# A change to a kernel

A Trainium2 kernel in Tile. Each change is traced through the code before it is run; then its result is given, and at the end why.

## The reference

~~~python
import numpy as np
def setup_inputs():
    batch, m, k, n = 16, 512, 1024, 768
    return {
        "input": np.random.randn(batch, m, k).astype(np.float32),
        "grad_output": np.random.randn(batch, m, n).astype(np.float32),
    }
def reference(input: np.ndarray, grad_output: np.ndarray) -> np.ndarray:
    grad_weight = np.einsum('bmk,bmn->kn', input, grad_output)
    return grad_weight.astype(np.float32)
import numpy as _np_drawn
_drawn = setup_inputs
def setup_inputs():
    _np_drawn.random.seed(62786533)
    return _drawn()
~~~

## The kernel

This version passes the check below.

~~~python
from contextlib import ExitStack
import concourse.bass as bass
import concourse.tile as tile
from concourse import bass_utils, mybir
from concourse._compat import with_exitstack
P = 128
NA = 512
SQ = 32
ORDER = (
    "A1! B1 N1 B2! N2 A2 N3! A3 B3 A4! B5 N5 B6! N7 A6 N8! A9! B10 N9 B12! N12! A12! "
    "B15 AB17! n17! AB26! n26! AB41! n41! AB47 A50! B50! N64!"
).split()
WARMUP = [512] * 9 + [128] * 4
XBUFS = 42
@with_exitstack
def kernel_body(
    ctx: ExitStack,
    tc: tile.TileContext,
    input: bass.AP,
    grad_output: bass.AP,
    out: bass.AP,
):
    nc = tc.nc
    bf16 = mybir.dt.bfloat16
    f32 = mybir.dt.float32
    B, M, K = input.shape
    _, _, N = grad_output.shape
    S = B * M // P
    KS = K // P
    NB = N - NA
    NT = NB // P
    KH = K // NA
    X = input.rearrange("b m k -> (b m) k")
    G = grad_output.rearrange("b m n -> (b m) n")
    OUT = out.rearrange("(ks p) n -> p ks n", p=P)
    head = ctx.enter_context(tc.tile_pool(name="head", bufs=1))
    xg = ctx.enter_context(tc.tile_pool(name="xg", bufs=XBUFS))
    accp = ctx.enter_context(tc.tile_pool(name="accp", bufs=1))
    psum = ctx.enter_context(tc.tile_pool(name="psum", bufs=1, space=bass.MemoryType.PSUM))
    acc = accp.tile([P, KS, NA], f32, name="acc")
    acct = accp.tile([P, NT, K], f32, name="acct")
    turned = accp.tile([P, K // SQ, SQ, NT], f32, name="turned")
    xs = [None] * S
    gwide = [None] * S
    gnarrow = [None] * S
    E = mybir.EngineType
    ctx.enter_context(tc.manual_schedule(engines={E.PE, E.DVE, E.Activation}))
    xf = head.tile([P, K], f32, name="xf")
    nc.sync.dma_start(out=xf[0 : P // 2], in_=X[0 : P // 2, :])
    nc.scalar.dma_start(out=xf[P // 2 : P], in_=X[P // 2 : P, :])
    ones = nc.const_aps.tensor(1.0, (P, P), bf16)
    wps = psum.tile([P, NA], f32, name="bank7")
    for i, cols in enumerate(WARMUP):
        nc.tensor.matmul(
            wps[:, 0:cols],
            ones,
            nc.const_aps.tensor(1.0, (P, cols), bf16),
            start=True,
            stop=True,
        )
    for s in range(S):
        gt = xg.tile([P, N], bf16, name="gt")
        nc.gpsimd.dma_start(out=gt, in_=G[s * P : (s + 1) * P, :])
        gwide[s] = gt[:, 0:NA]
        gnarrow[s] = gt[:, NA:N]
        if s > 0:
            xs[s] = xg.tile([P, K], bf16, name="xt")
            nc.gpsimd.dma_start(out=xs[s], in_=X[s * P : (s + 1) * P, :])
    xs[0] = head.tile([P, K], bf16, name="x0")
    for c in range(0, K, 512):
        nc.vector.tensor_copy(out=xs[0][:, c : c + 256], in_=xf[:, c : c + 256])
        nc.scalar.copy(out=xs[0][:, c + 256 : c + 512], in_=xf[:, c + 256 : c + 512])
    def add_out(dst, src):
        nc.vector.tensor_add(out=dst, in0=src, in1=dst)
    def copy_out(dst, src, i):
        if i % 2 == 0:
            nc.vector.tensor_copy(out=dst, in_=src)
        else:
            nc.scalar.copy(out=dst, in_=src)
    def wide_mm(bank, k, s, start, stop, c0=0, c1=NA):
        nc.tensor.matmul(
            bank, xs[s][:, k * P : (k + 1) * P], gwide[s][:, c0:c1], start=start, stop=stop
        )
    def narrow_mm(bank, t, h, s, start, stop):
        nc.tensor.matmul(
            bank,
            gnarrow[s].rearrange("p (r t) -> p t r", t=NT)[:, t],
            xs[s][:, h * NA : (h + 1) * NA],
            start=start,
            stop=stop,
        )
    class Part:
        def __init__(self, matmul, groups, dst):
            self.matmul = matmul
            self.groups = groups
            self.dst = dst
            self.done = 0
            self.first = True
            self.banks = {}
    wide_dst = lambda k: acc[:, k, :]
    narrow_dst = lambda t, h: acct[:, t, h * NA : (h + 1) * NA]
    parts = {
        "A": Part(wide_mm, [(k,) for k in range(KS // 2)], wide_dst),
        "B": Part(wide_mm, [(k,) for k in range(KS // 2, KS)], wide_dst),
        "N": Part(narrow_mm, [(t, h) for h in range(KH) for t in range(NT)], narrow_dst),
    }
    free = [f"bank{i}" for i in range(8)]
    def open_bank(part, i):
        name = free.pop(0)
        part.banks[i] = (name, psum.tile([P, NA], f32, name=name))
    def add_slice(part, i, s, first, last):
        group = part.groups[i]
        name, bank = part.banks[i]
        part.matmul(bank, *group, s, first, last)
        if not last:
            return
        dst = part.dst(*group)
        if part.first:
            copy_out(dst, bank, i)
        else:
            add_out(dst, bank)
        if part is parts["N"] and s == S - 1:
            t, h = group
            hb = NA // SQ
            nc.vector.transpose(
                out=turned[:, h * hb : (h + 1) * hb, :, t],
                in_=dst.rearrange("p (b r) -> p b r", r=SQ),
            )
        free.append(name)
        del part.banks[i]
        if not part.banks:
            part.first = False
    def slice_by_slice(names, upto, close):
        while any(parts[n].done < upto for n in names):
            for n in names:
                part = parts[n]
                s = part.done
                if s == upto:
                    continue
                part.done += 1
                first = not part.banks
                for i in range(len(part.groups)):
                    if first:
                        open_bank(part, i)
                for i in range(len(part.groups)):
                    add_slice(part, i, s, first, close and s == upto - 1)
    def bank_by_bank(part, upto):
        first = part.done
        part.done = upto
        for i in range(len(part.groups)):
            open_bank(part, i)
            for s in range(first, upto):
                add_slice(part, i, s, s == first, s == upto - 1)
    for step in ORDER:
        close = step.endswith("!")
        names = step.rstrip("!").rstrip("0123456789")
        upto = int(step.rstrip("!").lstrip("ABNn"))
        if names.islower():
            bank_by_bank(parts[names.upper()], upto)
        else:
            slice_by_slice(names, upto, close)
    rows_of = out.rearrange("(b r) n -> r b n", r=SQ)
    for a in range(P // SQ):
        c = NA + a * NT * SQ
        nc.scalar.dma_start(
            out=rows_of[:, :, c : c + NT * SQ],
            in_=turned[a * SQ : (a + 1) * SQ].rearrange("p b r t -> p b (r t)"),
        )
    for k in range(KS):
        slices = range(parts["A" if k < KS // 2 else "B"].done, S)
        pieces = [(0, NA)] if k < KS - 1 else [(0, 384), (384, NA)]
        for c0, c1 in pieces:
            name = free.pop(0)
            bank = psum.tile([P, NA], f32, name=name)[:, 0 : c1 - c0]
            for s in slices:
                wide_mm(bank, k, s, s == slices[0], s == slices[-1], c0, c1)
            add_out(acc[:, k, c0:c1], bank)
            free.append(name)
            W = P if k == 0 else NB if k < KS - 1 else c1 - c0
            for c in range(c0, c1, W):
                nc.sync.dma_start(out=OUT[:, k, c : c + W], in_=acc[:, k, c : c + W])
_INS = ['input', 'grad_output']
_OUTS = [((1024, 768), 'float32')]
def kernel(**inputs):
    import numpy as _np
    import concourse.bacc as _bacc
    import concourse.tile as _tile
    from concourse import mybir as _mybir
    from concourse.bass_utils import run_bass_kernel_spmd as _run
    nc = _bacc.Bacc("TRN2", target_bir_lowering=False, num_devices=1)
    arrays, args = {}, []
    for name in _INS:
        a = _np.ascontiguousarray(inputs[name])
        if a.dtype.kind in "iu":
            a = a.astype(_np.int64)
        arrays[f"in_{name}_dram"] = a
        args.append(nc.dram_tensor(f"in_{name}_dram", a.shape, _mybir.dt.from_np(a.dtype), kind="ExternalInput").ap())
    for i, (shape, dtype) in enumerate(_OUTS):
        dt = _mybir.dt.from_np(_np.dtype(dtype))
        args.append(nc.dram_tensor(f"out_{i}_dram", shape, dt, kind="ExternalOutput").ap())
    with _tile.TileContext(nc) as tc:
        kernel_body(tc, *args)
    r = _run(nc, [arrays], core_ids=[0])
    got = tuple(r.results[0][f"out_{i}_dram"] for i in range(len(_OUTS)))
    return got[0]
~~~

## The check

Each version is built for the chip and then run in the instruction-level simulator with its race detector on. The run must end, and the outputs must be finite and agree with the reference within bounds. A version can fail by a data race, a semaphore race, a deadlock, NaN or inf, wrong values, a read of memory that it has not written, or a refusal by the build. The simulator fills memory that was never written with NaN and refuses most reads of bytes that still belong to an earlier tile. Tile gives a tile its slot at its first write; tiles of one tag take their slots in the order in which the code first writes them, while other ready work may be reordered; a deadlock over slots is found when the kernel is built. The race detector takes semaphore waits and drains, with what follows from them, as order. Queue order serves between TensorE's matmuls and transposes, except in the row-tile case below; on another engine it does not order a compute instruction's write after an earlier compute instruction's read, whatever the distance. It also counts as data races, when nothing orders them, two engines on one PSUM bank and 32-partition quadrant, reads included; two matmuls from different row tiles of one tiling mode into one bank and quadrant; and two Pool instructions in which different Q7 cores both read or both write the same 16 partitions, the cores being counted from each operand's start partition. A wait on an engine's compute instruction covers its earlier compute instructions. Most reads of SBUF or PSUM bytes last written under another tensor's name are refused, padding included.

## Change 1, to the kernel above

~~~diff
--- before.py
+++ after.py
@@ -10,7 +10,7 @@
     "A1! B1 N1 B2! N2 A2 N3! A3 B3 A4! B5 N5 B6! N7 A6 N8! A9! B10 N9 B12! N12! A12! "
     "B15 AB17! n17! AB26! n26! AB41! n41! AB47 A50! B50! N64!"
 ).split()
-WARMUP = [512] * 9 + [128] * 4
+WARMUP = [512] * 9 + [128] * 3
 XBUFS = 42
 @with_exitstack
 def kernel_body(
@@ -45,9 +45,12 @@
     gnarrow = [None] * S
     E = mybir.EngineType
     ctx.enter_context(tc.manual_schedule(engines={E.PE, E.DVE, E.Activation}))
-    xf = head.tile([P, K], f32, name="xf")
-    nc.sync.dma_start(out=xf[0 : P // 2], in_=X[0 : P // 2, :])
-    nc.scalar.dma_start(out=xf[P // 2 : P], in_=X[P // 2 : P, :])
+    xf = [head.tile([P, K], f32, name=f"xf{s}") for s in range(2)]
+    gf = head.tile([P, NA], f32, name="gf")
+    nc.sync.dma_start(out=gf, in_=G[0:P, 0:NA])
+    nc.scalar.dma_start(out=xf[0][:, 0:NA], in_=X[0:P, 0:NA])
+    nc.sync.dma_start(out=xf[1][:, NA:K], in_=X[P : 2 * P, NA:K])
+    nc.scalar.dma_start(out=xf[0][:, NA:K], in_=X[0:P, NA:K])
     ones = nc.const_aps.tensor(1.0, (P, P), bf16)
     wps = psum.tile([P, NA], f32, name="bank7")
     for i, cols in enumerate(WARMUP):
@@ -60,16 +63,24 @@
         )
     for s in range(S):
         gt = xg.tile([P, N], bf16, name="gt")
-        nc.gpsimd.dma_start(out=gt, in_=G[s * P : (s + 1) * P, :])
+        xs[s] = xg.tile([P, K], bf16, name="xt")
         gwide[s] = gt[:, 0:NA]
         gnarrow[s] = gt[:, NA:N]
+        g0 = NA if s == 0 else 0
+        nc.gpsimd.dma_start(out=gt[:, g0:N], in_=G[s * P : (s + 1) * P, g0:N])
         if s > 0:
-            xs[s] = xg.tile([P, K], bf16, name="xt")
-            nc.gpsimd.dma_start(out=xs[s], in_=X[s * P : (s + 1) * P, :])
-    xs[0] = head.tile([P, K], bf16, name="x0")
-    for c in range(0, K, 512):
-        nc.vector.tensor_copy(out=xs[0][:, c : c + 256], in_=xf[:, c : c + 256])
-        nc.scalar.copy(out=xs[0][:, c + 256 : c + 512], in_=xf[:, c + 256 : c + 512])
+            x1 = NA if s == 1 else K
+            nc.gpsimd.dma_start(out=xs[s][:, 0:x1], in_=X[s * P : (s + 1) * P, 0:x1])
+    def round_by(engine, dst, src, c0, c1):
+        copy = nc.vector.tensor_copy if engine == "DVE" else nc.scalar.copy
+        copy(out=dst[:, c0:c1], in_=src[:, c0:c1])
+    round_by("DVE", gwide[0], gf, 0, 304)
+    round_by("ACT", gwide[0], gf, 304, NA)
+    for k in range(0, KS // 2, 2):
+        round_by("DVE", xs[0], xf[0], k * P, (k + 1) * P)
+        round_by("ACT", xs[0], xf[0], (k + 1) * P, (k + 2) * P)
+    round_by("DVE", xs[0], xf[0], NA, 6 * P)
+    round_by("ACT", xs[0], xf[0], 6 * P, K)
     def add_out(dst, src):
         nc.vector.tensor_add(out=dst, in0=src, in1=dst)
     def copy_out(dst, src, i):
@@ -102,7 +113,7 @@
     parts = {
         "A": Part(wide_mm, [(k,) for k in range(KS // 2)], wide_dst),
         "B": Part(wide_mm, [(k,) for k in range(KS // 2, KS)], wide_dst),
-        "N": Part(narrow_mm, [(t, h) for h in range(KH) for t in range(NT)], narrow_dst),
+        "N": Part(narrow_mm, [(t, h) for h in reversed(range(KH)) for t in range(NT)], narrow_dst),
     }
     free = [f"bank{i}" for i in range(8)]
     def open_bank(part, i):
@@ -151,7 +162,10 @@
             open_bank(part, i)
             for s in range(first, upto):
                 add_slice(part, i, s, s == first, s == upto - 1)
-    for step in ORDER:
+    for i, step in enumerate(ORDER):
+        if i == 1:
+            round_by("DVE", xs[1], xf[1], NA, 6 * P)
+            round_by("ACT", xs[1], xf[1], 6 * P, K)
         close = step.endswith("!")
         names = step.rstrip("!").rstrip("0123456789")
         upto = int(step.rstrip("!").lstrip("ABNn"))
@@ -168,7 +182,7 @@
         )
     for k in range(KS):
         slices = range(parts["A" if k < KS // 2 else "B"].done, S)
-        pieces = [(0, NA)] if k < KS - 1 else [(0, 384), (384, NA)]
+        pieces = [(0, NA)] if k < KS - 1 else [(0, 256), (256, 384), (384, NA)]
         for c0, c1 in pieces:
             name = free.pop(0)
             bank = psum.tile([P, NA], f32, name=name)[:, 0 : c1 - c0]
@@ -176,7 +190,7 @@
                 wide_mm(bank, k, s, s == slices[0], s == slices[-1], c0, c1)
             add_out(acc[:, k, c0:c1], bank)
             free.append(name)
-            W = P if k == 0 else NB if k < KS - 1 else c1 - c0
+            W = NB if k < 6 else c1 - c0
             for c in range(c0, c1, W):
                 nc.sync.dma_start(out=OUT[:, k, c : c + W], in_=acc[:, k, c : c + W])
 _INS = ['input', 'grad_output']
~~~

### Trace

1. The hunks in order.
- `WARMUP` loses one 128-column matmul into `wps` (tag `bank7`).
- `xf` becomes two fp32 tiles `xf0`, `xf1`; new `gf` [128, 512]; four HWDGE loads.
- `xs[0]` moves from `head` to pool `xg`, tag `xt`. Slice 0 of `gt` loads columns 512:768 only, slice 1 of `xt` columns 0:512 only. `round_by` copies fill `gwide[0]` and `xs[0]` after the load loop.
- The `N` groups run with h reversed.
- At ORDER index 1, copies fill `xs[1][:, 512:1024]`.
- Last k is cut into three pieces.
- Store width `W` changes.

2. Sizes: S = 64, KS = 8, NB = 256, NT = 2, KH = 2, XBUFS = 42. Nothing reads the result of the dropped warm-up matmul, and each remaining one has `start=True, stop=True`. `wps` is never read.

3. Who writes each byte of slice 0? `gf` is loaded whole from `G[0:P, 0:NA]`; copies 0:304 and 304:512 fill `gwide[0]`, and the DMA with `g0 = NA` fills 512:768. `xf[0]` gets 0:512 and 512:1024 from two DMAs. `range(0, KS // 2, 2)` gives k = 0, 2: copies 0:128, 128:256, 256:384, 384:512, then 512:768 and 768:1024. All 1024 columns are covered.

4. Slice 1: the DMA writes `xs[1][:, 0:512]` from rows 128:256. `xf[1]` is written only in 512:1024 and read only in 512:768 and 768:1024. Is `xs[1][:, 512:]` read before those copies? Step `A1!` reads slice 0 only; the copies are traced before `B1`, and `B2!` is the first reader. The test `if i == 1` closes this.

5. Legality: the four new loads are fp32 to fp32, so no cast falls on SP or ACT; the Trainium skill, DMA: Bandwidth & Descriptors, keeps casts to the GpSimd queue, where the bf16 loads stay. The copies are SBUF to SBUF on VectorE and ScalarE, one input each, element aligned (column 304 is byte 608). Neighbouring DVE and ACT copies write disjoint columns.

6. Space per partition. `xg`: 42 × (1536 + 2048) = 150,528 B. `accp`: 16,384 + 8,192 + 8,192 = 32,768 B. `head` grows from 6,144 to 4,096 + 4,096 + 2,048 = 10,240 B. Total 193,536 B against about 212,992 B usable; 19 KiB is spare.

7. Slots of tag `gt`: 64 tiles, 42 slots. Tile 0 is first written by `dma_start(out=gt[:, g0:N]` at s = 0, ahead of the other 63, so it holds a slot when the later copies fill 0:512. Tile 42 takes that slot once slice 0 has been read. The first-write order is 0, 1, …, 63.

8. Slots of tag `xt`: `xs[s] = xg.tile([P, K], bf16, name="xt")` now runs for s = 0 too, so 64 tiles share 42 slots. The DMA sits under `if s > 0:`. The first write of `xs[0]` is `round_by("DVE", xs[0], xf[0], k * P, (k + 1) * P)`, which stands after the whole loop. The code's first-write order is therefore xs[1], xs[2], …, xs[63], xs[0]. A slot is given at the first write, and tiles of one tag are first written in that order.

9. Running it by hand: xs[1] takes slot 0, xs[21] slot 20, xs[42] slot 41. xs[43] needs a released slot. xs[0] is 64th in line, behind xs[63]. Can any tile be released first? xs[1] is read by `A2`, `B2!` and `N2`. The schedule `tc.manual_schedule(engines={E.PE, E.DVE, E.Activation})` covers PE, and the first real matmul, `A1!` with k = 0, reads `xs[0][:, 0:128]`. The matmul of `A2` opens fresh banks, but `B2!` has `first` false: it accumulates onto the banks `B1` began from `xs[0][:, 512:]`, and `N2` onto those of `N1`. So xs[1] cannot be released before xs[0] is read, by data dependence alone.

10. Could later tiles free slots if work were reordered? Every group's chain begins at slice 0. Part A: the `A1!` close is `copy_out` into `acc`, and later closes are `add_out(dst, bank)`, which read `dst` after that copy. A reopened bank name comes from `free.pop(0)` with `bufs=1`, so it waits for the earlier tile of that name to be evacuated. `A1!` holds bank0 to bank3, `B1` bank4 to bank7, and `N1` pops bank0 to bank3 again after `A1!` appends them. All eight names are first used, after the warm-up, by groups that start on `xs[0]`. No matmul on slices 1 to 42 can start before xs[0] is written. The cycle is: xs[0] copy waits for its turn behind xs[43…63]; xs[43] waits for a free slot; a slot frees only after matmuls; the matmuls wait for xs[0]. In the passing version `x0` had its own tag in `head`, so it stood outside this line.

11. Even read loosely, with xs[0] allowed to ask early, the case is tight: only a request placed before the 42 loads take all slots would succeed. The stated order of first writes within a tag excludes it, since `xs[0]` is written last in the code.

12. Remaining places. Reversed `N` groups are (0,1), (1,1), (0,0), (1,0). `narrow_dst(t, h)` and the transpose target `turned[:, h * hb : (h + 1) * hb, :, t]` take t and h from `group`, so placement is unchanged; in `copy_out`, `i` only picks the copying engine. `N1` reads `xs[0][:, 512:1024]` first, which step 3 shows written.

13. Tail. After `A50!` and `B50!` slices run 50 to 63. For k = 7 the pieces 0:256, 256:384, 384:512 cover 512 columns, each in its own bank with start at s = 50. `W` is 256 for k = 0…5 (stores at 0 and 256), 512 for k = 6, and 256, 128, 128 for k = 7. Each store ends at its piece's `c1`, after the `add_out` on the same columns. Columns 0:512 of all eight row blocks are stored.

14. Weighing: coverage, casts, space, the group order and the tail all close. The one fault is the slot cycle on tag `xt` in steps 8 to 10, which follows from the order of first writes and 64 tiles over 42 slots, on every schedule. A deadlock over slots is found at build, before any run could show a race or a wrong value. The forecast is a deadlock.

Verdict before the run: it deadlocks (chance of passing: 14 in 100).

### Result

The version deadlocked.

~~~text
DeadlockException: Deadlock detected!
Tile gt_259 (needed by I-261, InstDMACopy from kernel.py::70) is waiting for a slot of tag 'gt' (without tag= or offset=, a tile's tag is its name) of pool 'xg' (bufs=42); all of that tag's slots are held by gt_103, gt_107, gt_111, gt_115, gt_119, gt_123, gt_127, gt_131, gt_135, gt_139, gt_143, gt_147, gt_151, gt_155, gt_159, gt_163, gt_167, gt_171, gt_175, gt_179, gt_183, gt_187, gt_191, gt_195, gt_199, gt_203, gt_207, gt_211, gt_215, gt_219, gt_223, gt_227, gt_231, gt_235, gt_239, gt_243, gt_247, gt_251, gt_255, gt_92, gt_95, gt_99.
Tile xt_264 (needed by I-266, InstDMACopy from kernel.py::73) is waiting for a slot of tag 'xt' (without tag= or offset=, a tile's tag is its name) of pool 'xg' (bufs=42); all of that tag's slots are held by xt_100, xt_104, xt_108, xt_112, xt_116, xt_120, xt_124, xt_128, xt_132, xt_136, xt_140, xt_144, xt_148, xt_152, xt_156, xt_160, xt_164, xt_168, xt_172, xt_176, xt_180, xt_184, xt_188, xt_192, xt_196, xt_200, xt_204, xt_208, xt_212, xt_216, xt_220, xt_224, xt_228, xt_232, xt_236, xt_240, xt_244, xt_248, xt_252, xt_256, xt_260, xt_96.
If the tiles on a line above must be live at the same time, raise bufs= for their tag or give some of them another tag.
  line 215, in kernel: with _tile.TileContext(nc) as tc:
~~~

## Trying a fix

Steps 8 to 10 found this fault. The message bears them out: xt_96 to xt_260 are slices 1 to 42 in all 42 slots, xt_264 is slice 43, and gt_259 is slice 42, stuck behind gt_92 to gt_255. `xs[0]` needs its own tag in `head`.

~~~diff
--- before.py
+++ after.py
@@ -64,5 +64,5 @@
     for s in range(S):
         gt = xg.tile([P, N], bf16, name="gt")
-        xs[s] = xg.tile([P, K], bf16, name="xt")
+        xs[s] = xg.tile([P, K], bf16, name="xt") if s > 0 else head.tile([P, K], bf16, name="x0")
         gwide[s] = gt[:, 0:NA]
         gnarrow[s] = gt[:, NA:N]
~~~

Tag `x0` has one tile and one slot, so the copies into `xs[0]` wait only for their loads and `A1!` can start. Tag `xt` again serves slices 1 to 63, each first written by its DMA in slice order. `head` grows by 2048 B to 12,288 B, for a total of 195,584 B, which fits. The staged half of `xs[1]`, the reversed groups and the third tail piece could still hide a fault, but their coverage and order recount cleanly. Chance of passing: 92 in 100.

The patched version passed the check.

The pass confirms that taking `xs[0]` out of tag `xt` cures the deadlock for the check; the patched version was not run on a chip. It adds no wait and gives up only the change's move of `xs[0]` into `xg`. "`xs[0]` needs its own tag in `head`" is too strong: first writing `xs[0]` ahead of the load loop would also put it first in line, though no run tested that.

## Why change 1 failed

The check's rule decides: a slot is given at the first write, and tiles of one tag are first written in the order in which the code writes them. Before the change, `xs[0]` was tile `x0` in `head`, alone in its tag, so its place after the load loop did no harm. The `gt` tiles already went through 42 slots then, because the matmuls on slice 0 could start and release them.

On a chip. The build stops while the instructions are being ordered, so no program exists and nothing reaches a chip.

The trace in hindsight. Step 8 decided it, and steps 9 and 10 closed the cycle. The message settles the doubt of step 11: `xs[0]` got no early slot. Step 7 made tile 42 of `gt` depend on slice 0 being read but did not say that it hangs too, which the message reports first. The patched version leaves coverage, group order and tail unchanged, so its pass supports steps 3 to 5 and 12. One sentence of step 13 is false, without bearing on the verdict: for k = 0…5 the first of the two stores ends at column 256, not at its piece's `c1`.

To carry over. When a change moves a tile into a tag that has more tiles than bufs, list the tag's tiles in the order of their first writes in the code, and check for each tile past the first bufs that an earlier tile of the tag that still holds a slot can be released without it or any later tile of the tag. Here `xs[0]` stood last in line, and no earlier tile could be released before it was read.
